# A change to a kernel

A Trainium2 kernel in Tile for eight cores. Each change is traced through the code before it is run; then its result is given, and at the end why.

## The inputs

From the reference program:

~~~python
D_MODEL = 1024
BATCH = 1
SEQ = 128
DEPTH = 2
DEC_BATCH = 1
DEC_SEQ = 512
PAST_LEN = 128
GRID_W = 64
HEAD_DIM = 64
N_HEADS = 8
N_KV_HEADS = 2
ATTN_WIDTH = N_HEADS * HEAD_DIM
KV_WIDTH = N_KV_HEADS * HEAD_DIM
POOL_WIDTH = D_MODEL - ATTN_WIDTH
POOL_WINDOWS = (2, 4, 8, 16)
N_POOL_GROUPS = 4
POOL_GROUP_DIM = POOL_WIDTH // N_POOL_GROUPS
IN_WIDTH = ATTN_WIDTH + 2 * KV_WIDTH + POOL_WIDTH
D_FF = 2816
CONV_WIDTH = 3
Q_BLOCK = 128
ROPE_THETA = 10000.0
EPS = 1e-6
N_MOD = 6
kernel_name = 'hybrid_attn_pool_diffusion_trunk'
_drawn_inputs = setup_float32
def setup_float32(seed: int = 0) -> dict:
    key = jax.random.key(0)
    ks = jax.random.split(key, 24)
    nrm = jax.random.normal
    f32 = jnp.float32
    d = D_MODEL
    return {
        'x_prompt': nrm(ks[0], (BATCH, SEQ, d), f32),
        'x_sample': nrm(ks[1], (DEC_BATCH, DEC_SEQ, d), f32),
        'cache_k': nrm(ks[2], (DEC_BATCH, DEPTH, PAST_LEN, N_KV_HEADS, HEAD_DIM), f32),
        'cache_v': nrm(ks[3], (DEC_BATCH, DEPTH, PAST_LEN, N_KV_HEADS, HEAD_DIM), f32),
        'c': nrm(ks[4], (DEC_BATCH, d), f32),
        'c_ctx': nrm(ks[5], (d,), f32),
        'w_mod': nrm(ks[6], (DEPTH, d, N_MOD * d), f32) * (0.5 * d ** -0.5),
        'b_mod': nrm(ks[7], (DEPTH, N_MOD * d), f32) * 0.01,
        'norm1_g': 1.0 + 0.05 * nrm(ks[8], (DEPTH, d), f32),
        'w_in': nrm(ks[9], (DEPTH, d, IN_WIDTH), f32) * d ** -0.5,
        'q_norm_g': 1.0 + 0.05 * nrm(ks[10], (DEPTH, HEAD_DIM), f32),
        'k_norm_g': 1.0 + 0.05 * nrm(ks[11], (DEPTH, HEAD_DIM), f32),
        'w_pool': nrm(ks[12], (DEPTH, N_POOL_GROUPS, POOL_GROUP_DIM, POOL_GROUP_DIM), f32) * POOL_GROUP_DIM ** -0.5,
        'pool_scale': 1.0 + 0.05 * nrm(ks[13], (DEPTH, POOL_WIDTH), f32),
        'w_out': nrm(ks[14], (DEPTH, d, d), f32) * d ** -0.5,
        'norm2_g': 1.0 + 0.05 * nrm(ks[15], (DEPTH, d), f32),
        'w_up': nrm(ks[16], (DEPTH, d, 2 * D_FF), f32) * d ** -0.5,
        'conv_w': nrm(ks[17], (DEPTH, CONV_WIDTH, 2 * D_FF), f32) * CONV_WIDTH ** -0.5,
        'conv_b': nrm(ks[18], (DEPTH, 2 * D_FF), f32) * 0.01,
        'w_down': nrm(ks[19], (DEPTH, D_FF, d), f32) * D_FF ** -0.5,
        'final_norm_g': 1.0 + 0.05 * nrm(ks[20], (d,), f32),
    }
def setup_float32(seed=0):
    import zlib
    import numpy as np
    out = dict(_drawn_inputs(seed))
    spreads = {}
    factors = {'cache_k': 8.0,
     'cache_v': 6.665,
     'b_mod': 3.696,
     'q_norm_g': 8.0,
     'pool_scale': 3.926,
     'conv_b': 8.0}
    for name, (base, spread) in spreads.items():
        noise = np.random.default_rng([zlib.crc32(name.encode()), seed]).standard_normal(out[name].shape)
        drawn = base * np.exp(spread * noise) if base else spread * noise
        out[name] = __import__('jax').numpy.asarray(drawn.astype(out[name].dtype))
    for name, factor in factors.items():
        out[name] = (out[name] * factor).astype(out[name].dtype)
    return out
def setup_inputs():
    return {k: jnp.asarray(v).astype(jnp.bfloat16) for k, v in setup_float32(0).items()}
~~~

## The kernel

This version passes the check below. Parts that the changes do not touch are left out, as marked.

~~~python
import numpy as np
from concourse import mybir
import concourse.bass as bass
BF = mybir.dt.bfloat16
F32 = mybir.dt.float32
HF = mybir.dt.float16
AF = mybir.ActivationFunctionType
OP = mybir.AluOpType
AX = mybir.AxisListType
PSUM = bass.MemoryType.PSUM
F32R = mybir.dt.float32r
EPS = 1e-6
NT = 640
CH = [(0, 256, 0), (256, 256, 0), (512, 128, 1)]
GROUPS = [list(range(8))]
MW = [128, 128, 96]
def input_shard_spec():
    eight = ("core_a", "core_b", "hbm")
    return {
        "x_sample": (None, None, eight),
        "x_prompt": (None, None, eight),
        "c": (None, eight),
# ... lines 23 to 53 left out
    pb = np.zeros((4, 128, 6, 128), np.float32)
    def band(w, L):
        m = np.zeros((L, L), np.float32)
        for q in range(L):
            lo, hi = max(q - w // 2, 0), min(q + (w - w // 2), L)
            m[lo:hi, q] = 1.0 / (hi - lo)
            m[q, q] -= 1.0
        return m
# ... lines 62 to 73 left out
    def __init__(self, tc, engine):
        self._tc, self._engine = tc, engine
    def __getattr__(self, name):
        call = getattr(self._engine, name)
        def run(*args, **kw):
            return self._tc.keep_in_program_order(call(*args, **kw))
        return run
def kernel(tc, ins, outs):
    nc = tc.nc
    V, S, T = (_InOrder(tc, e) for e in (nc.vector, nc.scalar, nc.tensor))
    G, SP = _InOrder(tc, nc.gpsimd), nc.sync
# ... lines 85 to 93 left out
    with es:
        cp = es.enter_context(tc.tile_pool(name="const", bufs=1))
        wp = es.enter_context(tc.tile_pool(name="work", bufs=2))
        pm = es.enter_context(tc.tile_pool(name="pm", bufs=4, space=PSUM))
        ps2 = es.enter_context(tc.tile_pool(name="ps2", bufs=2, space=PSUM))
        def ct(shape, dt, name, tag=None):
            return cp.tile(shape, dt, name=name, tag=tag or name)
        def table(name):
            S.preload_act_table_set(name)
        def tab(inst):
            return inst
        def scoped(label):
            def deco(fn):
                def run(*a):
                    tag = "_".join(str(v) for v in a if isinstance(v, int))
                    with nc.named_scope(f"{label}_{tag}"):
                        return fn(*a)
                return run
            return deco
        chain = {"after": None, "prev": [], "depth": 2}
        sync = mybir.DependencyInfo(mybir.DependencyClass.Sync, mybir.DependencyReason.DATA)
        def load(out, in_):
            d = SP.dma_start(out=out, in_=in_)
            if chain["after"] is not None:
                tc.add_manual_dep(d.ins, chain["after"].ins.name, sync, reason="later load")
                depth = chain["depth"]
                if len(chain["prev"]) >= depth:
                    tc.add_manual_dep(d.ins, chain["prev"][-depth].ins.name, sync, reason="few loads in flight")
                chain["prev"].append(d)
# ... lines 123 to 132 left out
        def load_wmod(l, j0, j1):
            load(out=wmod[l][:, j0 * 1024:j1 * 1024], in_=ins["w_mod"][l][:, j0 * 1024:j1 * 1024])
# ... lines 135 to 143 left out
        win = [ct([128, 8, 512], BF, "win0")]
        wup = [ct([128, 8, 704], BF, "wup0")]
# ... lines 146 to 151 left out
        vuc_t = ct([128, 2, 128], BF, "vuc")
# ... lines 153 to 158 left out
        def load_qk(l):
            w = ins["w_in"][l].rearrange("(k p) f -> p k f", p=128)
            load(out=win[l][:, :, 0:64], in_=w[:, :, bass.ds(pid * 64, 64)])
            load(out=win[l][:, :, 64:128], in_=w[:, :, bass.ds(kvh * 64 + 512, 64)])
        def load_vu(l):
            w = ins["w_in"][l].rearrange("(k p) f -> p k f", p=128)
            load(out=win[l][:, :, 128:192], in_=w[:, :, bass.ds(kvh * 64 + 640, 64)])
            load(out=win[l][:, :, 192:256], in_=w[:, :, bass.ds(pid * 64 + 768, 64)])
        def load_kv_all(l):
            w = ins["w_in"][l].rearrange("(k p) f -> p k f", p=128)
            load(out=win[l][:, :, 256:512], in_=w[:, :, 512:768])
        def load_out(l):
            w = ins["w_out"][l]
            load(out=wo1[l][64:128, :, :], in_=w[0:512, :].rearrange("(r c) n -> c r n", c=64))
            load(out=wo2[l][:], in_=w[512:1024, :].rearrange("(g d) n -> d g n", d=128))
            load(out=wpl[l][:], in_=ins["w_pool"][l].rearrange("g c d -> c g d"))
        def load_up(l):
            w = ins["w_up"][l].rearrange("(k p) f -> p k f", p=128)
            for h in range(2):
                for k in (0, 4):
                    load(out=wup[l][:, k:k + 4, h * 352:h * 352 + 352], in_=w[:, k:k + 4, bass.ds(pid * 352 + h * 2816, 352)])
        def load_down(l):
            load(out=wdn[l][:, 0:2, :], in_=ins["w_down"][l, 0:256, :].rearrange("(k p) f -> p k f", p=128))
            load(out=wdn[l][0:96, 2, :], in_=ins["w_down"][l, 256:352, :])
# ... lines 183 to 188 left out
        def load_rest(l):
            load_kv_all(l)
# ... lines 191 to 199 left out
        X = ct([128, NT], F32, "X")
        kT = [ct([65, 640], HF, f"kT{l}") for l in range(2)]
        kTp = [ct([65, 128], HF, f"kTp{l}") for l in range(2)]
        qT = [ct([65, NT], HF, f"qT{l}") for l in range(2)]
        vu = [ct([128, 5, 192], HF, f"vu{l}") for l in range(2)]
        nmp = ct([128, 5, 65], HF, "nmp")
        Z = [ct([128, 514], HF, f"Z{m}") for m in range(6)]
        Zp = [ct([128, 130], HF, f"Zp{m}") for m in range(6)]
        def init_rest():
            V.memset(nmp[:], 0.0)
            for m in range(6):
                V.memset(Z[m][:, 0:514:513], 0.0)
                V.memset(Zp[m][:, 0:130:129], 0.0)
            for l in range(2):
                V.memset(kT[l][64:65, :], 1.0)
                V.memset(kTp[l][64:65, :], 1.0)
                V.memset(vu[l][:, :, 0:64], 1.0)
                V.memset(vuc_t[:, l, 0:64], 1.0)
        def per_chunk(fn):
            return [fn(ci, c) for ci, c in enumerate(CH)]
        mod_r = [ct([128, 8, 4], F32, "modr0"), ct([128, 8, 8], F32, "modr1"), ct([128, 8, 12], F32, "modr2")]
        mix_r = [per_chunk(lambda ci, c: ct([128, 8, c[1]], HF, f"mixr_{ci}"))] * 2
        ag2_r = [per_chunk(lambda ci, c: ct([128, 8, c[1]], HF, f"ag2r_{ci}"))] * 2
        ag2_q = [per_chunk(lambda ci, c: ct([8, c[1]], F32R, f"ag2q_{ci}"))] * 2
        dn_r = [per_chunk(lambda ci, c: ct([128, 8, c[1]], HF, f"dnr_{ci}"))] * 2
        ag1_q = per_chunk(lambda ci, c: ct([8, c[1]], F32R, f"ag1q_{ci}"))
        fin_b = per_chunk(lambda ci, c: ct([128, 4 * (c[1] // 128) * 130], F32, f"finr_{ci}"))
        ag1_r = [fin_b[ci][:, 0:4 * W].bitcast(HF).rearrange("p (r w) -> p r w", r=8) for ci, (t0, W, s) in enumerate(CH)]
        fin_r = [fin_b[ci][:].rearrange("p (r w) -> p r w", r=8) for ci, (t0, W, s) in enumerate(CH)]
        shared = [t[:] for t in mod_r]
        for grp in (mix_r[0], ag2_r[0], ag2_q[0], dn_r[0], ag1_q, fin_b):
            shared += [t[:] for t in grp]
        cc = es.enter_context(tc.collective(replica_groups=GROUPS, shared_outs=shared, sems=42))
        sems = iter(cc.sems)
        def ag(dst, src):
            sem = next(sems)
            inc = cc.remote_dma_broadcast_einops(dst[:], src, remote_sem=sem, repeat="R p f -> S p R f")
            cc.wait_inc(sem, inc, acquire=[dst[:]])
        def ag_row(dst, src):
            sem = next(sems)
            inc = cc.remote_dma_broadcast_einops(dst[:], src, remote_sem=sem, repeat="R p f -> S (R p) f")
            cc.wait_inc(sem, inc, acquire=[dst[:]])
        def a2a(dst, src):
            sem = next(sems)
            inc = cc.remote_dma_broadcast_einops(dst[:], src, remote_sem=sem, rearrange="R p S f -> S p R f")
            cc.wait_inc(sem, inc, acquire=[dst[:]])
        def mm(out, lhsT, rhs, k, n):
            return T.matmul(out, lhsT, rhs, start=(k == 0), stop=(k == n - 1))
        def bank(name="acc"):
            return pm.tile([128, 512], F32, name=name, tag="acc")
# ... lines 250 to 253 left out
        p = bank()
        mm(p[:, 0:2], csil[:], ident[0:2, 0:2], 0, 1)
        sT = ct([128, 2], HF, "sT")
        V.tensor_copy(sT[:], p[:, 0:2])
        ovT = ct([128, 19], F32, "ovT")
        m = [ct([128, 6, 2], F32, f"m{l}") for l in range(2)]
        @scoped('mod_send')
        def mod_send(l, j0, j1, i):
            n = j1 - j0
            pj = bank()
            for r in range(8):
                for j in range(n):
                    c = (r * n + j) * 2
                    o = (j0 + j) * 1024 + r * 128
                    mm(pj[:, c:c + 2], wmod[l][:, o:o + 128], sT[:], 0, 1)
            ms = wp.tile([128, 8, 12], F32, name="ms", tag="ms")
            V.tensor_copy(ms[:, :, 0:2 * n], pj[:, 0:16 * n].rearrange("p (r f) -> p r f", r=8))
            a2a(mod_r[i], ms[:, :, 0:2 * n])
        @scoped('mod_recv')
        def mod_recv(l, j0, j1, i):
            n = j1 - j0
            red = wp.tile([128, 12], F32, name="red", tag="red")
            V.tensor_reduce(red[:, 0:2 * n], mod_r[i][:].rearrange("p r f -> p f r"), AX.X, OP.add)
            V.tensor_tensor(
                m[l][:, j0:j1, :],
                red[:, 0:2 * n].rearrange("p (j s) -> p j s", s=2),
                ovT[:, 6 * l + j0:6 * l + j1].unsqueeze(2).to_broadcast([128, n, 2]),
                OP.add,
            )
        G1 = [ct([128, 2], F32, f"G1{l}") for l in range(2)]
        G2 = [ct([128, 2], F32, f"G2{l}") for l in range(2)]
        def prep_ov():
            p = bank()
            mm(p[:, 0:19], ov[:], ident[0:19, 0:19], 0, 1)
            V.tensor_copy(ovT[:], p[:, 0:19])
# ... lines 289 to 292 left out
        @scoped('prep_att')
        def prep_att(l):
            V.tensor_scalar(cosg[l][:], trig[:, 0:512], ovT[:, 17 + l:18 + l], None, OP.mult)
            V.tensor_scalar(permg[l][:], perm, ovT[:, 17 + l:18 + l], None, OP.mult)
        @scoped('prep_crk')
        def prep_crk(l):
            p = bank()
            mm(p[0:64, 0:128], crk[l], ident, 0, 1)
            V.tensor_copy(kT[l][0:64, 0:128], p[0:64, 0:128])
# ... lines 302 to 304 left out
        def prep_pool(l):
            if l == 0:
                p = bank()
                mm(p[:, 0:8], psr[:], ident[0:8, 0:8], 0, 1)
                V.tensor_copy(pscT[:], p[:, 0:8])
            G.tensor_copy(weff[l][64:128, :, :], wo1[l][64:128, :, :])
            wos[l] = wp.tile([128, 4, 128], HF, name="wos", tag="wos", bufs=1)
            for g in range(4):
                G.tensor_scalar(wos[l][:, g, :], wo2[l][:, g, :], pscT[:, 4 * l + g:4 * l + g + 1], None, OP.mult)
        def prep_out(l):
# ... lines 315 to 317 left out
            wplT[l] = wp.tile([128, 4, 128], HF, name="wplT", tag="wplT", bufs=1)
# ... lines 319 to 330 left out
            yield
        def mcol(mt):
            return (mt // 3) * 352 + (mt % 3) * 128
        @scoped('prep_cw')
        def prep_cw():
            for mt in range(6):
                w = MW[mt % 3]
                p = bank()
                mm(p[0:w, 0:8], cv[:, mcol(mt):mcol(mt) + w], ident[0:8, 0:8], 0, 1)
                V.tensor_copy(cw[0:w, mt, :], p[0:w, 0:8])
        class Stage:
            def __init__(self, label, gen):
                self.label, self.gen = label, gen
            def __call__(self, n=1):
                out = None
                for _ in range(n):
                    with nc.named_scope(self.label):
                        out = next(self.gen)
                return out
            def rest(self):
                with nc.named_scope(self.label):
                    for _ in self.gen:
                        pass
        def stage(label):
            def deco(fn):
                def make(*a):
                    tag = "_".join(str(v) for v in a if isinstance(v, int))
                    return Stage(f"{label}_{tag}", fn(*a))
                return make
            return deco
        PREP_OUT = stage('prep_out')(prep_out)
        def warm(n):
            p = bank("warm")
            for _ in range(n):
                T.matmul(p[:], ident, trig[:, 0:512], start=True, stop=True)
        @stage('P')
        def P(l, ci, h):
            t0, W, s = CH[ci]
            def vu_tile(j):
                jt = t0 // 128 + j
                p = bank("pvu")
                for k in range(8):
                    mm(p[:, 0:128], h[:, k, j * 128:(j + 1) * 128], win[l][:, k, 128:256], k, 8)
                if s:
                    V.tensor_copy(vu[l][:, jt, 64:192], p[:, 0:128])
                else:
                    S.activation(vu[l][:, jt, 64:192], p[:, 0:128], AF.Copy)
            p = bank("pqk")
            for k in range(8):
                mm(p[:, 0:W], win[l][:, k, 0:128], h[:, k, :], k, 8)
            y = wp.tile([128, W], HF, name="y", tag=f"y{W}")
            if s:
                V.tensor_copy(y[:], p[:, 0:W])
            else:
                S.activation(y[:], p[:, 0:W], AF.Copy)
            sq = wp.tile([128, W], BF, name="sq", tag=f"sq{W}")
            V.tensor_tensor(sq[:], y[:], y[:], OP.mult)
            yield
            vu_tile(0)
            yield
            pms = bank("pms")
            mm(pms[:, 0:W], blk, sq[:], 0, 1)
            ln = wp.tile([128, W], F32, name="ln", tag=f"ln{W}")
            rs = wp.tile([128, W], HF, name="rs", tag=f"rs{W}")
            S.activation(ln[:], pms[:, 0:W], AF.Ln, bias=eps_t[:])
            S.activation(rs[:], ln[:], AF.Exp, bias=lnb[:], scale=-0.5)
            t1 = wp.tile([128, W], HF, name="t1", tag=f"t1{W}")
            if s == 0:
                prot = bank("prot")
                mm(prot[:, 0:W], permg[l][:], y[:], 0, 1)
                t2 = wp.tile([128, W], HF, name="t2", tag=f"t2{W}")
                V.tensor_tensor(t1[:], y[:], cosg[l][:, t0:t0 + W], OP.mult)
                V.tensor_tensor(t2[:], prot[:, 0:W], trig[:, 512 + t0:512 + t0 + W], OP.mult)
                V.tensor_tensor(t1[:], t1[:], t2[:], OP.add)
                kd = kT[l][0:64, 128 + t0:128 + t0 + W]
            else:
                V.tensor_scalar(t1[:], y[:], ovT[:, 17 + l:18 + l], None, OP.mult)
                kd = kTp[l][0:64, 0:W]
            V.tensor_tensor(kd, t1[64:128, :], rs[64:128, :], OP.mult)
            V.tensor_tensor(qT[l][0:64, t0:t0 + W], t1[0:64, :], rs[0:64, :], OP.mult)
            yield
            if s == 0:
                vu_tile(1)
                yield
            else:
                p = bank("pkv")
                for k in range(8):
                    mm(p[:, 0:256], h[:, k, :], win[l][:, k, 256:512], k, 8)
                kv = wp.tile([128, 256], F32, name="kv", tag="kv", bufs=1)
                S.activation(kv[:], p[:, 0:256], AF.Copy)
                yield
                kvo = wp.tile([128, 256], BF, name="kvo", tag="kvo", bufs=1)
                ksq = wp.tile([128, 128], F32, name="ksq", tag="ksq", bufs=1)
                kss = wp.tile([128, 2], F32, name="kss", tag="kss")
                for hh in range(2):
                    S.activation(ksq[:, hh * 64:hh * 64 + 64], kv[:, hh * 64:hh * 64 + 64], AF.Square, accum_out=kss[:, hh:hh + 1])
                S.activation(kss[:], kss[:], AF.Ln, bias=eps_t[:], scale=1.0 / 64)
                S.activation(kss[:], kss[:], AF.Exp, scale=-0.5)
                G.tensor_copy(kvo[:, 128:256], kv[:, 128:256])
                for hh in range(2):
                    V.scalar_tensor_tensor(kvo[:, hh * 64:hh * 64 + 64], kv[:, hh * 64:hh * 64 + 64], kss[:, hh:hh + 1], kgb[l], OP.mult, OP.mult)
                SP.dma_start(out=outs[2][0, l].rearrange("t h d -> t (h d)"), in_=kvo[:, 0:128])
                SP.dma_start(out=outs[3][0, l].rearrange("t h d -> t (h d)"), in_=kvo[:, 128:256])
                yield
        @stage('ATT')
        def ATT(l, ci):
            t0, W, s = CH[ci]
            nq = W // 128
            nk = 640 if s == 0 else 128
            nkt = nk // 128
            keys = kT[l] if s == 0 else kTp[l]
            for j in range(nq):
                jt = t0 // 128 + j
                sc = ps2.tile([128, 640], F32, name="sc", tag="wide")
                q = qT[l][0:64, jt * 128:(jt + 1) * 128]
                T.matmul(sc[:, 0:min(nk, 512)], q, keys[0:64, 0:min(nk, 512)], start=True, stop=True)
                if nk > 512:
                    T.matmul(sc[:, 512:640], q, keys[0:64, 512:640], start=True, stop=True)
                V.tensor_reduce(nmp[:, jt, 64:65], sc[:, 0:nk], AX.X, OP.max, negate=True)
                yield
            pn = bank("pn")
            for j in range(nq):
                jt = t0 // 128 + j
                T.matmul(pn[0:65, j * 128:(j + 1) * 128], nmp[:, jt, :], ident, start=True, stop=True)
            if ci == 1:
                V.tensor_copy(qT[l][64:65, t0:t0 + W], pn[64:65, 0:W])
            else:
                S.activation(qT[l][64:65, t0:t0 + W], pn[64:65, 0:W], AF.Copy)
            yield
            PT = wp.tile([128, nkt, W], HF, name="PT", tag=f"PT{s}", bufs=2 - s)
            qa = qT[l][0:65, t0:t0 + W]
            for j0 in range(0, nkt, 2):
                n = min(2, nkt - j0)
                p = bank("pst")
                for j in range(j0, j0 + n):
                    T.matmul(p[:, (j - j0) * W:(j - j0 + 1) * W], keys[0:65, j * 128:(j + 1) * 128], qa, start=True, stop=True)
                S.activation(PT[:, j0:j0 + n, :], p[:, 0:n * W].rearrange("p (j w) -> p j w", w=W), AF.Exp)
                yield
            po = bank("po")
            for j in range(nkt):
                if s == 0:
                    vv = vuc[l][:, 0:128] if j == 0 else vu[l][:, j - 1, 0:128]
                else:
                    vv = vu[l][:, 4, 0:128]
                mm(po[:, 0:W], vv, PT[:, j, :], j, nkt)
            rec = wp.tile([128, W], F32, name="rec", tag=f"rec{W}")
            V.reciprocal(rec[64:128, :], po[0:64, 0:W])
            V.tensor_tensor(msgs[ci][64:128, :], po[64:128, 0:W], rec[64:128, :], OP.mult)
            ag(mix_r[l][ci], msgs[ci][:])
            yield
        msgs = [ct([128, W], HF, f"msg{ci}") for ci, (t0, W, s) in enumerate(CH)]
        @stage('POOL')
        def POOL(l, ci):
            t0, W, s = CH[ci]
            pp = bank("pp")
            for j in range(W // 128):
                jt = t0 // 128 + j
                if s:
                    srcs = [(4, 5)]
                else:
                    srcs = [(jt, 0 if jt == 0 else 2 if jt == 3 else 1)]
                    if jt > 0:
                        srcs.append((jt - 1, 3))
                    if jt < 3:
                        srcs.append((jt + 1, 4))
                for i, (sj, b) in enumerate(srcs):
                    mm(pp[0:64, j * 128:(j + 1) * 128], vu[l][:, sj, 128:192], ptab[:, b, :], i, len(srcs))
            if s:
                V.tensor_copy(msgs[ci][0:64, :], pp[0:64, 0:W])
            else:
                S.activation(msgs[ci][0:64, :], pp[0:64, 0:W], AF.Copy)
            yield
        @stage('SQ')
        def SQ(ci, dstq):
            t0, W, s = CH[ci]
            xq = wp.tile([128, W], BF, name="xq", tag=f"xq{W}")
            if s:
                V.tensor_tensor(xq[:], X[:, t0:t0 + W], X[:, t0:t0 + W], OP.mult)
            else:
                S.activation(xq[:], X[:, t0:t0 + W], AF.Square)
            yield
            pq = bank("pq")
            mm(pq[0:1, 0:W], ones_c[:], xq[:], 0, 1)
            qr = wp.tile([1, W], F32R, name="qr", tag=f"qr{W}")
            last = V.tensor_copy(qr[:], pq[0:1, 0:W]) if s else S.activation(qr[:], pq[0:1, 0:W], AF.Copy)
            ag_row(dstq, qr[:])
            yield last
        @stage('H')
        def H(ci, Gs, sh, dst, dstq):
            t0, W, s = CH[ci]
            pr = bank("pr")
            mm(pr[:, 0:W], ones8[:], dstq[:], 0, 1)
            ln = wp.tile([128, W], F32, name="rln", tag=f"ln{W}")
            rb = wp.tile([128, W], F32, name="rb", tag=f"rec{W}")
            S.activation(ln[:], pr[:, 0:W], AF.Ln, bias=eps_t[:], scale=1.0 / 1024)
            S.activation(rb[:], ln[:], AF.Exp, scale=-0.5)
            yield
            xs = wp.tile([128, W], F32, name="xs", tag=f"xs{W}")
            V.scalar_tensor_tensor(xs[:], X[:, t0:t0 + W], Gs[:, s:s + 1], rb[:], OP.mult, OP.mult)
            hs = wp.tile([128, W], HF, name="hs", tag=f"hs{W}")
            last = V.tensor_scalar(hs[:], xs[:], sh[:, s:s + 1], None, OP.add)
            ag(dst, hs[:])
            yield last
        @stage('O')
        def O(l, ci):
            t0, W, s = CH[ci]
            p = bank("po2")
            for k in range(8):
                mm(p[:, 0:W], weff[l][:, k, :], mix_r[l][ci][:, k, :], k, 8)
            V.scalar_tensor_tensor(X[:, t0:t0 + W], p[:, 0:W], m[l][:, 2, s:s + 1], X[:, t0:t0 + W], OP.mult, OP.add)
            yield
        C0 = [ct([128, 640], HF, f"C0_{mt}") for mt in range(6)]
        act = [ct([128, NT], HF, f"act{i}") for i in range(3)]
        first_u = []
        @stage('U')
        def U(l, ci):
            t0, W, s = CH[ci]
            h = ag2_r[l][ci]
            o = 512 if s else 0
            a, b = (0, W) if s else (0, 255) if t0 == 0 else (255, 512)
            n = b - a
            def finish(i):
                w = MW[i]
                sl = wp.tile([128, 264], HF, name="sl", tag="sl")
                S.activation(sl[0:w, 0:n], C0[i][0:w, o + a:o + b], AF.Silu)
                E = V if i == 2 or s else G
                E.tensor_tensor(act[i][0:w, o + a:o + b], sl[0:w, 0:n], C0[3 + i][0:w, o + a:o + b], OP.mult)
            for i in range(3):
                w = MW[i]
                for half in range(2):
                    mt = half * 3 + i
                    p = bank("pu")
                    for k in range(8):
                        first_u.append(mm(p[0:w, 0:W], wup[l][:, k, mcol(mt):mcol(mt) + w], h[:, k, :], k, 8))
                    z = Z[mt] if s == 0 else Zp[mt]
                    zt = t0 if s == 0 else 0
                    S.activation(z[0:w, 1 + zt:1 + zt + W], p[0:w, 0:W], AF.Copy)
                    cc0 = C0[mt][0:w, t0:t0 + W]
                    bias, scale = cw[0:w, mt, 6 + l:7 + l], cw[0:w, mt, 3 * l + 1:3 * l + 2]
                    if half and i == 2:
                        V.tensor_scalar(cc0, z[0:w, 1 + zt:1 + zt + W], scale, bias, OP.mult, OP.add)
                    else:
                        S.activation(cc0, p[0:w, 0:W], AF.Identity, bias=bias, scale=scale)
                    for tap, mm_ in (((0, mt - 3), (0, mt), (2, mt - 3), (2, mt)) if half else ()):
                        zz = Z[mm_] if s == 0 else Zp[mm_]
                        cx = C0[mm_][0:w, o + a:o + b]
                        V.scalar_tensor_tensor(cx, zz[0:w, a + tap:b + tap], cw[0:w, mm_, 3 * l + tap:3 * l + tap + 1], cx, OP.mult, OP.add)
                    if half == 0 and i and not s:
                        finish(i - 1)
                    yield
            for i in range(0 if s else 2, 3):
                finish(i)
            yield
        @stage('D')
        def D(l, ci):
            t0, W, s = CH[ci]
            src = mix_r[l][ci]
            for mp in range(4):
                p = bank("pd")
                for mi in range(2):
                    mo = mp * 2 + mi
                    for k in range(3):
                        w = MW[k]
                        mm(p[:, mi * W:(mi + 1) * W], wdn[l][0:w, k, mo * 128:(mo + 1) * 128], act[k][0:w, t0:t0 + W], k, 3)
                o = src[:, 2 * mp:2 * mp + 2, 0:W]
                i = p[:, 0:2 * W].rearrange("p (m w) -> p m w", w=W)
                if mp % 2:
                    S.activation(o, i, AF.Copy)
                else:
                    V.tensor_copy(o, i)
                if mp == 3:
                    a2a(dn_r[l][ci], src[:, :, 0:W])
                yield
        @stage('R')
        def R(l, ci):
            t0, W, s = CH[ci]
            p = bank("prd")
            for k in range(8):
                mm(p[:, 0:W], ident, dn_r[l][ci][:, k, :], k, 8)
            V.scalar_tensor_tensor(X[:, t0:t0 + W], p[:, 0:W], m[l][:, 5, s:s + 1], X[:, t0:t0 + W], OP.mult, OP.add)
            yield
        @stage('FIN')
        def FIN(ci):
            t0, W, s = CH[ci]
            n = W // 128
            xg = wp.tile([128, W], HF, name="xg", tag=f"hs{W}")
            V.tensor_scalar(xg[:], X[:, t0:t0 + W], ovT[:, 16:17], None, OP.mult)
            xq = wp.tile([128, W], BF, name="xq", tag=f"xq{W}")
            S.activation(xq[:], X[:, t0:t0 + W], AF.Square)
            fm = wp.tile([128, 130], F32, name="fm", tag="fm", bufs=3)
            p = bank("pf")
            pq = bank("pfq")
            for j in range(n):
                mm(p[:, j * 128:(j + 1) * 128], xg[:, j * 128:(j + 1) * 128], ident, 0, 1)
            for j in range(n):
                mm(pq[:, j:j + 1], xq[:, j * 128:(j + 1) * 128], ones_c[:], 0, 1)
            S.activation(fm[:, 0:W // 2].bitcast(HF), p[:, 0:W], AF.Copy)
            V.tensor_copy(fm[:, W // 2:W // 2 + n], pq[:, 0:n])
            ag(fin_r[ci], fm[:, 0:W // 2 + n])
            yield
            fr = fin_r[ci]
            ss = wp.tile([128, 2], F32, name="ss", tag="ss")
            V.tensor_reduce(ss[:, 0:n], fr[:, :, W // 2:W // 2 + n].rearrange("p r n -> p n r"), AX.X, OP.add)
            rr = wp.tile([128, 2], F32, name="rr", tag="rr")
            S.activation(rr[:, 0:n], ss[:, 0:n], AF.Ln, bias=eps_t[:], scale=1.0 / 1024)
            S.activation(rr[:, 0:n], rr[:, 0:n], AF.Exp, scale=-0.5)
            for j in range(n):
                ot = wp.tile([128, 8, 128], BF, name="ot", tag="ot", bufs=5)
                src = fr[:, :, j * 64:(j + 1) * 64].bitcast(HF)
                V.tensor_scalar(ot[:, 0:5, :], src[:, 0:5, :], rr[:, j:j + 1], None, OP.mult)
                S.activation(ot[:, 5:8, :], src[:, 5:8, :], AF.Copy, scale=rr[:, j:j + 1])
                dst = outs[0][0] if s else outs[1][0, t0 + j * 128:t0 + (j + 1) * 128, :]
                SP.dma_start(out=dst, in_=ot[:].rearrange("p r f -> p (r f)"))
            yield
        @stage('ENTRY')
        def ENTRY(ci):
            t0, W, s = CH[ci]
            p = bank("px")
            for j in range(W // 128):
                mm(p[:, j * 128:(j + 1) * 128], xown[:, t0 // 128 + j, :], ident, 0, 1)
            V.tensor_copy(X[:, t0:t0 + W], p[:, 0:W])
            yield
        A1, A2, B = 0, 1, 2
        def h1(l, ci):
            return H(ci, G1[l], m[l][:, 0, :], ag1_r[ci], ag1_q[ci])
        def h2(l, ci):
            return H(ci, G2[l], m[l][:, 3, :], ag2_r[l][ci], ag2_q[l][ci])
        def go(*stages):
            out = None
            for st in stages:
                out = st(2) if st.label[0] in "HS" else st()
            return out
        go(ENTRY(A1), ENTRY(A2), ENTRY(B))
        go(SQ(A1, ag1_q[A1]))
        mod_send(0, 0, 2, 0)
        go(SQ(A2, ag1_q[A2]))
        chain["after"], chain["depth"] = go(SQ(B, ag1_q[B])), 8
        prep_ov()
        load_vu(0)
        load(out=trig[:], in_=d_trig[:, :])
        G.dma_start(out=crk_t[:], in_=ins["cache_k"][0, :, :, 0, :].rearrange("l t d -> t l d"))
        G.dma_start(out=vuc_t[:, :, 64:128], in_=ins["cache_v"][0, :, :, 0, :].rearrange("l t d -> t l d"))
        mod_recv(0, 0, 2, 0)
        V.tensor_scalar(G1[0][:], m[0][:, 1, :], 1.0, ovT[:, 12:13], OP.add, OP.mult)
        last_h = go(h1(0, A1), h1(0, A2), h1(0, B))
        init_rest()
        prep_att(0)
        chain["after"], chain["depth"] = last_h, 3
        load(out=ptab[:], in_=d_pool[bass.ds(pgrp * 128, 128), :].rearrange("p (b t) -> p b t", t=128))
        load_out(0)
        for j in range(2, 6):
            load_wmod(0, j, j + 1)
        load_up(0)
        load_kv_all(0)
        G.dma_start(out=kgb_t[:].rearrange("p l d -> p (l d)"), in_=ins["k_norm_g"].rearrange("l d -> (l d)").partition_broadcast(128))
        G.dma_start(out=psr[:], in_=ins["pool_scale"].rearrange("l (g d) -> (l g) d", d=128))
        pa1 = P(0, A1, ag1_r[A1])
        pa1(4)
        for l in range(2):
            pa2, pb = P(l, A2, ag1_r[A2]), P(l, B, ag1_r[B])
            aa1, aa2, ab = ATT(l, A1), ATT(l, A2), ATT(l, B)
            pa2(2)
            prep_crk(l)
            pa2(2)
            go(POOL(l, A1))
            if l == 0:
                mod_send(0, 2, 6, 1)
                prep_pool(0)
                po = PREP_OUT(0)
            aa1(2)
            aa2(1)
            if l == 0:
                po(1)
            aa1(1)
            aa2(1)
            go(POOL(l, A2))
            aa1(2)
            aa2(1)
            aa1(1)
            aa2(1)
            aa1(1)
            aa2(3)
            if l == 0:
                po(1)
                mod_recv(0, 2, 6, 1)
                V.tensor_scalar(G2[0][:], m[0][:, 4, :], 1.0, ovT[:, 14:15], OP.add, OP.mult)
                prep_cw()
            pb(3)
            ha1, ha2, hb = h2(l, A1), h2(l, A2), h2(l, B)
            sa1, sa2, sb = SQ(A1, ag2_q[l][A1]), SQ(A2, ag2_q[l][A2]), SQ(B, ag2_q[l][B])
            u1, u2, ub = U(l, A1), U(l, A2), U(l, B)
            go(POOL(l, B))
            go(O(l, A1))
            sa1(1)
            ab(1)
            sa1(1)
            go(O(l, A2))
            sa2(1)
            ab(1)
            sa2(1)
            ha1(1)
            ab(1)
            ha1(1)
            ha2(1)
            ab(1)
            ha2(1)
            pb(2)
            u1(1)
            go(O(l, B))
            sb(2)
            if l == 0:
                prep_att(1)
                chain["after"], chain["depth"] = first_u[0], 4
                wmod[1] = ct([128, 6144], BF, "wmod1", "wmod")
                load_wmod(1, 0, 2)
                load_wmod(1, 2, 4)
                load_wmod(1, 4, 6)
                load_down(0)
                wo1.append(ct([128, 8, 128], BF, "wo11", "wo1"))
                wo2.append(ct([128, 4, 128], BF, "wo21", "wo2"))
                wpl.append(ct([128, 4, 128], BF, "wpl1", "wpl"))
                win.append(ct([128, 8, 512], BF, "win1"))
                wup.append(ct([128, 8, 704], BF, "wup1"))
                wdn.append(ct([128, 3, 1024], BF, "wdn1"))
                load_qk(1)
                load_vu(1)
                load_out(1)
                load_kv_all(1)
            u1(1)
            hb(1)
            table("silu_and_others")
            hb(1)
            u1(4)
            u2(1)
            u1(1)
            u2(5)
            if l == 0:
                prep_pool(1)
            d1, d2, db = D(l, A1), D(l, A2), D(l, B)
            ub(1)
            u2(1)
            ub(3)
            d1(1)
            ub(1)
            d1(1)
            ub(1)
            d1(2)
            ub(1)
            table("natural_log_exp_and_others")
            d2(4)
            if l == 0:
                mod_send(1, 0, 6, 2)
                sa1, sa2, sb = SQ(A1, ag1_q[A1]), SQ(A2, ag1_q[A2]), SQ(B, ag1_q[B])
                ha1, ha2, hb = h1(1, A1), h1(1, A2), h1(1, B)
                go(R(l, A1))
                sa1(1)
                db(2)
                sa1(1)
                go(R(l, A2))
                sa2(1)
                db(1)
                sa2(1)
                ha1(1)
                mod_recv(1, 0, 6, 2)
                V.tensor_scalar(G1[1][:], m[1][:, 1, :], 1.0, ovT[:, 13:14], OP.add, OP.mult)
                ha1(1)
                db(1)
                V.tensor_scalar(G2[1][:], m[1][:, 4, :], 1.0, ovT[:, 15:16], OP.add, OP.mult)
                ha2(2)
                po = PREP_OUT(1)
                po(2)
                pa1 = P(1, A1, ag1_r[A1])
                pa1(2)
                go(R(l, B))
                sb(1)
                pa1(2)
                sb(1)
                last_h = hb(2)
                chain["after"], chain["depth"] = last_h, 4
                load_up(1)
                load_down(1)
            else:
                f = [FIN(ci) for ci in (A1, A2, B)]
                go(R(l, A1))
                db(4)
                go(f[A1], R(l, A2), f[A2], f[A1], R(l, B), f[B], f[A2], f[B])
~~~

## The check

Each version is built for the chip and then run in the instruction-level simulator with its race detector on. The run must end, and the outputs must be finite and agree with the reference within bounds. A version can fail by a data race, a semaphore race, a deadlock, NaN or inf, wrong values, a read of memory that it has not written, or a refusal by the build. The simulator fills memory that was never written with NaN and refuses most reads of bytes that still belong to an earlier tile. Tile gives a tile its slot at its first write; tiles of one tag take their slots in the order in which the code first writes them, while other ready work may be reordered; a deadlock over slots is found when the kernel is built. The race detector takes semaphore waits and drains, with what follows from them, as order. Queue order serves between TensorE's matmuls and transposes, except in the row-tile case below; on another engine it does not order a compute instruction's write after an earlier compute instruction's read, whatever the distance. It also counts as data races, when nothing orders them, two engines on one PSUM bank and 32-partition quadrant, reads included; two matmuls from different row tiles of one tiling mode into one bank and quadrant; and two Pool instructions in which different Q7 cores both read or both write the same 16 partitions, the cores being counted from each operand's start partition. A wait on an engine's compute instruction covers its earlier compute instructions. Most reads of SBUF or PSUM bytes last written under another tensor's name are refused, padding included.

## Change 1, to the kernel above

~~~diff
--- before.py
+++ after.py
@@ -210,21 +210,21 @@
             for m in range(6):
                 V.memset(Z[m][:, 0:514:513], 0.0)
                 V.memset(Zp[m][:, 0:130:129], 0.0)
-            for l in range(2):
-                V.memset(kT[l][64:65, :], 1.0)
-                V.memset(kTp[l][64:65, :], 1.0)
-                V.memset(vu[l][:, :, 0:64], 1.0)
-                V.memset(vuc_t[:, l, 0:64], 1.0)
+        def init_att(l):
+            V.memset(kT[l][64:65, :], 1.0)
+            V.memset(kTp[l][64:65, :], 1.0)
+            V.memset(vu[l][:, :, 0:64], 1.0)
+            V.memset(vuc_t[:, l, 0:64], 1.0)
         def per_chunk(fn):
             return [fn(ci, c) for ci, c in enumerate(CH)]
         mod_r = [ct([128, 8, 4], F32, "modr0"), ct([128, 8, 8], F32, "modr1"), ct([128, 8, 12], F32, "modr2")]
         mix_r = [per_chunk(lambda ci, c: ct([128, 8, c[1]], HF, f"mixr_{ci}"))] * 2
-        ag2_r = [per_chunk(lambda ci, c: ct([128, 8, c[1]], HF, f"ag2r_{ci}"))] * 2
+        ag2_r = [per_chunk(lambda ci, c: ct([128, 8, c[1] + 2], HF, f"ag2r_{ci}"))] * 2
         ag2_q = [per_chunk(lambda ci, c: ct([8, c[1]], F32R, f"ag2q_{ci}"))] * 2
         dn_r = [per_chunk(lambda ci, c: ct([128, 8, c[1]], HF, f"dnr_{ci}"))] * 2
         ag1_q = per_chunk(lambda ci, c: ct([8, c[1]], F32R, f"ag1q_{ci}"))
         fin_b = per_chunk(lambda ci, c: ct([128, 4 * (c[1] // 128) * 130], F32, f"finr_{ci}"))
-        ag1_r = [fin_b[ci][:, 0:4 * W].bitcast(HF).rearrange("p (r w) -> p r w", r=8) for ci, (t0, W, s) in enumerate(CH)]
+        ag1_r = [fin_b[ci][:, 0:4 * (W + 2)].bitcast(HF).rearrange("p (r w) -> p r w", r=8) for ci, (t0, W, s) in enumerate(CH)]
         fin_r = [fin_b[ci][:].rearrange("p (r w) -> p r w", r=8) for ci, (t0, W, s) in enumerate(CH)]
         shared = [t[:] for t in mod_r]
         for grp in (mix_r[0], ag2_r[0], ag2_q[0], dn_r[0], ag1_q, fin_b):
@@ -377,7 +377,7 @@
                     S.activation(vu[l][:, jt, 64:192], p[:, 0:128], AF.Copy)
             p = bank("pqk")
             for k in range(8):
-                mm(p[:, 0:W], win[l][:, k, 0:128], h[:, k, :], k, 8)
+                mm(p[:, 0:W], win[l][:, k, 0:128], h[:, k, 0:W], k, 8)
             y = wp.tile([128, W], HF, name="y", tag=f"y{W}")
             if s:
                 V.tensor_copy(y[:], p[:, 0:W])
@@ -415,7 +415,7 @@
             else:
                 p = bank("pkv")
                 for k in range(8):
-                    mm(p[:, 0:256], h[:, k, :], win[l][:, k, 256:512], k, 8)
+                    mm(p[:, 0:256], h[:, k, 0:W], win[l][:, k, 256:512], k, 8)
                 kv = wp.tile([128, 256], F32, name="kv", tag="kv", bufs=1)
                 S.activation(kv[:], p[:, 0:256], AF.Copy)
                 yield
@@ -473,8 +473,10 @@
                 else:
                     vv = vu[l][:, 4, 0:128]
                 mm(po[:, 0:W], vv, PT[:, j, :], j, nkt)
+            ln = wp.tile([128, W], F32, name="aln", tag=f"ln{W}")
             rec = wp.tile([128, W], F32, name="rec", tag=f"rec{W}")
-            V.reciprocal(rec[64:128, :], po[0:64, 0:W])
+            S.activation(ln[64:128, :], po[0:64, 0:W], AF.Ln)
+            S.activation(rec[64:128, :], ln[64:128, :], AF.Exp, scale=-1.0)
             V.tensor_tensor(msgs[ci][64:128, :], po[64:128, 0:W], rec[64:128, :], OP.mult)
             ag(mix_r[l][ci], msgs[ci][:])
             yield
@@ -515,22 +517,34 @@
             last = V.tensor_copy(qr[:], pq[0:1, 0:W]) if s else S.activation(qr[:], pq[0:1, 0:W], AF.Copy)
             ag_row(dstq, qr[:])
             yield last
+        @stage('XS')
+        def XS(ci, Gs, sh, dst):
+            t0, W, s = CH[ci]
+            hs = wp.tile([128, W + 2], HF, name="hs", tag=f"hs{W}")
+            V.tensor_copy(hs[:, W:W + 2].bitcast(F32), sh[:, s:s + 1])
+            last = V.tensor_scalar(hs[:, 0:W], X[:, t0:t0 + W], Gs[:, s:s + 1], None, OP.mult)
+            ag(dst, hs[:])
+            yield last
         @stage('H')
-        def H(ci, Gs, sh, dst, dstq):
+        def H(ci, dst, dstq):
             t0, W, s = CH[ci]
             pr = bank("pr")
             mm(pr[:, 0:W], ones8[:], dstq[:], 0, 1)
             ln = wp.tile([128, W], F32, name="rln", tag=f"ln{W}")
-            rb = wp.tile([128, W], F32, name="rb", tag=f"rec{W}")
+            rb = wp.tile([128, W], HF, name="rb", tag=f"rb{W}")
             S.activation(ln[:], pr[:, 0:W], AF.Ln, bias=eps_t[:], scale=1.0 / 1024)
             S.activation(rb[:], ln[:], AF.Exp, scale=-0.5)
             yield
-            xs = wp.tile([128, W], F32, name="xs", tag=f"xs{W}")
-            V.scalar_tensor_tensor(xs[:], X[:, t0:t0 + W], Gs[:, s:s + 1], rb[:], OP.mult, OP.mult)
-            hs = wp.tile([128, W], HF, name="hs", tag=f"hs{W}")
-            last = V.tensor_scalar(hs[:], xs[:], sh[:, s:s + 1], None, OP.add)
-            ag(dst, hs[:])
-            yield last
+            for k0 in (0, 4):
+                for a in (k0, k0 + 2):
+                    V.tensor_tensor(dst[:, a:a + 2, 0:W], dst[:, a:a + 2, 0:W], rb[:].unsqueeze(1).to_broadcast([128, 2, W]), OP.mult)
+                for k in range(k0, k0 + 4):
+                    hk, shk = dst[:, k, 0:W], dst[:, k, W:W + 2].bitcast(F32)
+                    if k % 2 and s == 0:
+                        S.activation(hk, hk, AF.Identity, bias=shk)
+                    else:
+                        V.tensor_scalar(hk, hk, shk, None, OP.add)
+            yield
         @stage('O')
         def O(l, ci):
             t0, W, s = CH[ci]
@@ -539,6 +553,7 @@
                 mm(p[:, 0:W], weff[l][:, k, :], mix_r[l][ci][:, k, :], k, 8)
             V.scalar_tensor_tensor(X[:, t0:t0 + W], p[:, 0:W], m[l][:, 2, s:s + 1], X[:, t0:t0 + W], OP.mult, OP.add)
             yield
+        A1, A2, B = 0, 1, 2
         C0 = [ct([128, 640], HF, f"C0_{mt}") for mt in range(6)]
         act = [ct([128, NT], HF, f"act{i}") for i in range(3)]
         first_u = []
@@ -561,7 +576,7 @@
                     mt = half * 3 + i
                     p = bank("pu")
                     for k in range(8):
-                        first_u.append(mm(p[0:w, 0:W], wup[l][:, k, mcol(mt):mcol(mt) + w], h[:, k, :], k, 8))
+                        first_u.append(mm(p[0:w, 0:W], wup[l][:, k, mcol(mt):mcol(mt) + w], h[:, k, 0:W], k, 8))
                     z = Z[mt] if s == 0 else Zp[mt]
                     zt = t0 if s == 0 else 0
                     S.activation(z[0:w, 1 + zt:1 + zt + W], p[0:w, 0:W], AF.Copy)
@@ -575,10 +590,10 @@
                         zz = Z[mm_] if s == 0 else Zp[mm_]
                         cx = C0[mm_][0:w, o + a:o + b]
                         V.scalar_tensor_tensor(cx, zz[0:w, a + tap:b + tap], cw[0:w, mm_, 3 * l + tap:3 * l + tap + 1], cx, OP.mult, OP.add)
-                    if half == 0 and i and not s:
+                    if half == 0 and i and ci == A2:
                         finish(i - 1)
                     yield
-            for i in range(0 if s else 2, 3):
+            for i in range(2 if ci == A2 else 0, 3):
                 finish(i)
             yield
         @stage('D')
@@ -650,11 +665,14 @@
                 mm(p[:, j * 128:(j + 1) * 128], xown[:, t0 // 128 + j, :], ident, 0, 1)
             V.tensor_copy(X[:, t0:t0 + W], p[:, 0:W])
             yield
-        A1, A2, B = 0, 1, 2
         def h1(l, ci):
-            return H(ci, G1[l], m[l][:, 0, :], ag1_r[ci], ag1_q[ci])
+            return H(ci, ag1_r[ci], ag1_q[ci])
         def h2(l, ci):
-            return H(ci, G2[l], m[l][:, 3, :], ag2_r[l][ci], ag2_q[l][ci])
+            return H(ci, ag2_r[l][ci], ag2_q[l][ci])
+        def x1(l, ci):
+            return XS(ci, G1[l], m[l][:, 0, :], ag1_r[ci])()
+        def x2(l, ci):
+            return XS(ci, G2[l], m[l][:, 3, :], ag2_r[l][ci])()
         def go(*stages):
             out = None
             for st in stages:
@@ -668,13 +686,21 @@
         prep_ov()
         load_vu(0)
         load(out=trig[:], in_=d_trig[:, :])
+        ha1, ha2, hb = h1(0, A1), h1(0, A2), h1(0, B)
+        ha1(1)
+        mod_recv(0, 0, 2, 0)
+        V.tensor_scalar(G1[0][:], m[0][:, 1, :], 1.0, ovT[:, 12:13], OP.add, OP.mult)
+        x1(0, A1)
+        x1(0, A2)
+        last_h = x1(0, B)
         G.dma_start(out=crk_t[:], in_=ins["cache_k"][0, :, :, 0, :].rearrange("l t d -> t l d"))
         G.dma_start(out=vuc_t[:, :, 64:128], in_=ins["cache_v"][0, :, :, 0, :].rearrange("l t d -> t l d"))
-        mod_recv(0, 0, 2, 0)
-        V.tensor_scalar(G1[0][:], m[0][:, 1, :], 1.0, ovT[:, 12:13], OP.add, OP.mult)
-        last_h = go(h1(0, A1), h1(0, A2), h1(0, B))
+        ha2(1)
+        hb(1)
+        prep_att(0)
+        ha1(1)
+        init_att(0)
         init_rest()
-        prep_att(0)
         chain["after"], chain["depth"] = last_h, 3
         load(out=ptab[:], in_=d_pool[bass.ds(pgrp * 128, 128), :].rearrange("p (b t) -> p b t", t=128))
         load_out(0)
@@ -685,7 +711,9 @@
         G.dma_start(out=kgb_t[:].rearrange("p l d -> p (l d)"), in_=ins["k_norm_g"].rearrange("l d -> (l d)").partition_broadcast(128))
         G.dma_start(out=psr[:], in_=ins["pool_scale"].rearrange("l (g d) -> (l g) d", d=128))
         pa1 = P(0, A1, ag1_r[A1])
-        pa1(4)
+        pa1(2)
+        ha2(1)
+        pa1(2)
         for l in range(2):
             pa2, pb = P(l, A2, ag1_r[A2]), P(l, B, ag1_r[B])
             aa1, aa2, ab = ATT(l, A1), ATT(l, A2), ATT(l, B)
@@ -714,32 +742,29 @@
                 po(1)
                 mod_recv(0, 2, 6, 1)
                 V.tensor_scalar(G2[0][:], m[0][:, 4, :], 1.0, ovT[:, 14:15], OP.add, OP.mult)
-                prep_cw()
+            hb(1)
             pb(3)
             ha1, ha2, hb = h2(l, A1), h2(l, A2), h2(l, B)
             sa1, sa2, sb = SQ(A1, ag2_q[l][A1]), SQ(A2, ag2_q[l][A2]), SQ(B, ag2_q[l][B])
             u1, u2, ub = U(l, A1), U(l, A2), U(l, B)
+            go(O(l, A1))
+            x2(l, A1)
+            sa1(1)
             go(POOL(l, B))
-            go(O(l, A1))
-            sa1(1)
-            ab(1)
             sa1(1)
             go(O(l, A2))
+            x2(l, A2)
             sa2(1)
             ab(1)
+            ha1(1)
             sa2(1)
-            ha1(1)
             ab(1)
             ha1(1)
             ha2(1)
-            ab(1)
-            ha2(1)
-            pb(2)
+            if l == 0:
+                prep_cw()
             u1(1)
-            go(O(l, B))
-            sb(2)
             if l == 0:
-                prep_att(1)
                 chain["after"], chain["depth"] = first_u[0], 4
                 wmod[1] = ct([128, 6144], BF, "wmod1", "wmod")
                 load_wmod(1, 0, 2)
@@ -756,11 +781,20 @@
                 load_vu(1)
                 load_out(1)
                 load_kv_all(1)
+            ha2(1)
+            ab(1)
             u1(1)
+            ab(1)
+            pb(1)
+            u1(2)
+            pb(1)
+            go(O(l, B))
+            x2(l, B)
+            sb(2)
+            u1(2)
             hb(1)
             table("silu_and_others")
             hb(1)
-            u1(4)
             u2(1)
             u1(1)
             u2(5)
@@ -775,37 +809,44 @@
             d1(1)
             ub(1)
             d1(2)
+            if l == 0:
+                mod_send(1, 0, 6, 2)
             ub(1)
             table("natural_log_exp_and_others")
             d2(4)
             if l == 0:
-                mod_send(1, 0, 6, 2)
                 sa1, sa2, sb = SQ(A1, ag1_q[A1]), SQ(A2, ag1_q[A2]), SQ(B, ag1_q[B])
                 ha1, ha2, hb = h1(1, A1), h1(1, A2), h1(1, B)
+                prep_att(1)
+                mod_recv(1, 0, 6, 2)
+                V.tensor_scalar(G1[1][:], m[1][:, 1, :], 1.0, ovT[:, 13:14], OP.add, OP.mult)
+                V.tensor_scalar(G2[1][:], m[1][:, 4, :], 1.0, ovT[:, 15:16], OP.add, OP.mult)
                 go(R(l, A1))
+                x1(1, A1)
                 sa1(1)
-                db(2)
+                db(1)
                 sa1(1)
                 go(R(l, A2))
+                x1(1, A2)
                 sa2(1)
                 db(1)
+                ha1(1)
                 sa2(1)
+                db(2)
                 ha1(1)
-                mod_recv(1, 0, 6, 2)
-                V.tensor_scalar(G1[1][:], m[1][:, 1, :], 1.0, ovT[:, 13:14], OP.add, OP.mult)
-                ha1(1)
-                db(1)
-                V.tensor_scalar(G2[1][:], m[1][:, 4, :], 1.0, ovT[:, 15:16], OP.add, OP.mult)
-                ha2(2)
+                ha2(1)
                 po = PREP_OUT(1)
-                po(2)
+                init_att(1)
                 pa1 = P(1, A1, ag1_r[A1])
                 pa1(2)
+                ha2(1)
+                pa1(2)
+                po(1)
                 go(R(l, B))
-                sb(1)
-                pa1(2)
-                sb(1)
-                last_h = hb(2)
+                last_h = x1(1, B)
+                sb(2)
+                po(1)
+                hb(1)
                 chain["after"], chain["depth"] = last_h, 4
                 load_up(1)
                 load_down(1)
~~~

### Trace

1. Hunks in order.
 - `init_rest` loses its per-layer memsets to `init_att(l)`: kT, kTp, vu, vuc_t.
 - `ag2_r` rows grow to `c[1] + 2` fp16. `ag1_r` becomes a view of `4 * (W + 2)` fp32 words of `fin_b`.
 - P and U slice `h[:, k, 0:W]`.
 - ATT replaces `V.reciprocal` by Ln and Exp on ScalarE; `aln` joins tag `ln{W}`.
 - New stage XS sends unnormalised `X*G` plus the shift. H becomes an in-place normalisation of the gathered rows, with new tag `rb{W}`; tag `xs{W}` disappears.
 - `A1, A2, B` move up. U's `finish` calls inside the loop run only for A2.
 - `h1`, `h2`, `x1`, `x2` are defined, and the main sequence is reordered (prep_cw, prep_att(1), mod_send(1), mod_recv(1), ab, pb, u1, db, po).

2. View sizes. For W=256, `fin_b` holds 4·2·130 = 1040 words and the view takes 4·258 = 1032, that is 2064 fp16 = 8·258. For W=128 it holds 520 and the view takes 4·130 = 520 exactly. In bounds. `hs[:]` is `[128, W+2]`, matching `R p f -> S p R f`. `fin_r` shares the same tensor name, so no name change arises.

3. Shift words. `hs[:, W:W + 2].bitcast(F32)` starts at byte 512 or 256. In `dst`, row k starts at k·516 (or k·260) and the shift at +512 (+256): always a multiple of 4, as the Trainium skill's SBUF page requires of an fp32 operand. Is every sent byte written? Columns 0:W by `tensor_scalar` and W:W+2 by `tensor_copy`, so yes. Could the fp32 halves look like fp16 NaN? The low half of a shift may, but only as bytes being carried: every arithmetic read either stops at W or bitcasts back to F32. The printed code gives no arithmetic on them as fp16. A checker that inspected DMA data by dtype would be the one risk left here.

4. FIN's `xg` shares tag `hs{W}` at W elements and reads only those it writes. Space: `rb` adds 2·(512+256) = 1536 B, removed `xs` frees 2·(1024+512) = 3072 B, and buffer rows add under 200 B. The total falls.

5. Semaphores, with `sems=42`. Per layer: mix 3, XS twice 6, SQ twice 6, dn 3 = 18, so 36; plus mod 3 and fin 3 = 42. H no longer draws, XS draws in its place. All cores run the same order, so each name pairs up.

6. Does sending before the SQ gather let a remote write hit rows still being read? Previously H waited on all cores' squares first. For `x1(1, A1)`: X comes from `R(0, A1)`, which needs `dn_r` from every core. A core sends that at `if mp == 3: a2a(...)`, behind its D matmuls. P(0,·) matmuls that read `ag1_r`, including pkv at the second-last `pb(1)`, precede D on TensorE, whose matmuls complete in program order by the Trainium skill's TensorE page. The H writes and shift reads precede those P matmuls by data dependence. Closed.

7. `x2(1, ci)` into `ag2_r`: it follows `O(1, ci)`, which needs mix from all cores. Each sends mix after ATT(1) matmuls, later on TensorE than U(0)'s reads. `x1(1, B)` follows `go(R(l, B))`, also after all P(0,B). FIN into `fin_b` follows R(1), after P(1). The q buffers are sent after O or R, after their `ones8` readers. Layer-1 mix writes follow h from all cores, hence all received `dn_r` pieces; D's source has been read. Closed.

8. H in place. `rb[:].unsqueeze(1).to_broadcast([128, 2, W])` matches `dst[:, a:a+2, 0:W]`. The trips a=0,2, then k=0..3, then a=4,6, k=4..7 cover all eight rows. Odd k goes to S for s=0, even to V; bias and scalar are fp32 `[128,1]`. The reads of dst follow the wait acquired in XS: x1 precedes every second H step, and in the middle A1 `x2` precedes `ha1(1)` twice. Numerically (X·G)·rb + shift is the former formula with two more fp16 roundings of about 5e-4.

9. ATT's Ln. `po[0:64]` is a sum of exponentials with the maximum subtracted, about 1 or more and at most 640 or so; Ln is finite and Exp(-ln) is the reciprocal. Output partitions 64:128 from input 0:64 is the same shift the reciprocal made. V reads `po[64:128]` only after `rec`, so S and V do not meet in that bank. `aln` writes and reads only 64:128.

10. Generator counts.
 - U has 7 yields. u1: 1+1+2+2 = 6 before `table("silu_and_others")`, then 1. For A1 the three `finish` calls sit in trip 7, after the table switch. u2: 1+5+1 = 7. ub: 1+3+1+1+1 = 7.
 - ab: four single steps for ATT's 4, after `POOL(l, B)` has filled `msgs[2]`.
 - pb: 3+1+1 = 5. db: 1+1+2 = 4. po: 1+1. pa1: 2+2.
 - SQ and H each get 2; layer-1 hb takes its second at the loop's `hb(1)` before `pb(3)`, which reads those rows.

11. Does delaying A1's finish harm act or C0? u1 finishes columns 0:255; the interleaved u2 step writes 256:512 of C0_0. D(A1) needs column 255, from u2's finish, and `d1` begins after `u2(1)`. Closed.

12. Moved producers. `prep_cw` precedes the first `u1(1)`; `prep_ov` and trig precede `prep_att(0)`; `prep_att(1)` precedes P(1). `init_att(0)` precedes P(0,A1), and `init_att(1)` precedes P(1,A1) and ATT(1). G1[1], G2[1] follow `mod_recv(1,...)`, which follows `mod_send(1,...)`. `first_u[0]` exists after the u1 step before the chain. cosg and permg declarations are left out.

13. Slots. `rb256` is held by ha1 and ha2 at once at the start: two buffers, and the third allocation comes after both second steps. `ln{W}` is consumed inside its step. The loads gated by `first_u[0]` now precede layer 0's kvo output in code, but that matmul needs neither `ha2` nor pb; no cycle.

14. Weighing: the riskiest new access is the early remote write of `x1(1, ci)` over `ag1_r`. It is closed by `if mp == 3: a2a(dn_r[l][ci], ...)`, behind TensorE order. The remaining doubt is the fp32 shift carried in fp16 rows, and rounding. The forecast is that the version passes.

Verdict before the run: it passes the check (chance of passing: 75 in 100).

### Result

The version produced NaN or inf.

~~~text
concourse.bass_interp.WorkerFailure: Worker process crashed during simulation: 1 (exit code 1), 2 (exit code 1), 3 (exit code 1), 4 (exit code 1), 5 (exit code 1), 7 (exit code 1), 8 (exit code 1)
Worker 1 raised bass_rust.NonfiniteError: hs_320 has 2 nan elements, 0.006056201550387597%
(The other workers' errors are in this exception's `raised`, and on stderr.)
~~~

## Trying a fix

Step 3 named this risk: raw fp32 shift words in fp16 rows. `hs_320` has 128·258 = 33024 elements, and 2 of them are 0.006056 percent, so it is a W=256 tile of `XS`, sent by `ag(dst, hs[:])` as fp16. Sender and receiver need F32 words.

~~~diff
--- before.py
+++ after.py
@@ -220,5 +220,7 @@
         mod_r = [ct([128, 8, 4], F32, "modr0"), ct([128, 8, 8], F32, "modr1"), ct([128, 8, 12], F32, "modr2")]
         mix_r = [per_chunk(lambda ci, c: ct([128, 8, c[1]], HF, f"mixr_{ci}"))] * 2
-        ag2_r = [per_chunk(lambda ci, c: ct([128, 8, c[1] + 2], HF, f"ag2r_{ci}"))] * 2
+        ag2_b = per_chunk(lambda ci, c: ct([128, 4 * (c[1] + 2)], F32, f"ag2r_{ci}"))
+        ag2_r = [[t[:].bitcast(HF).rearrange("p (r w) -> p r w", r=8) for t in ag2_b]] * 2
+        ag2_f = [t[:].rearrange("p (r w) -> p r w", r=8) for t in ag2_b]
         ag2_q = [per_chunk(lambda ci, c: ct([8, c[1]], F32R, f"ag2q_{ci}"))] * 2
         dn_r = [per_chunk(lambda ci, c: ct([128, 8, c[1]], HF, f"dnr_{ci}"))] * 2
@@ -226,7 +228,8 @@
         fin_b = per_chunk(lambda ci, c: ct([128, 4 * (c[1] // 128) * 130], F32, f"finr_{ci}"))
         ag1_r = [fin_b[ci][:, 0:4 * (W + 2)].bitcast(HF).rearrange("p (r w) -> p r w", r=8) for ci, (t0, W, s) in enumerate(CH)]
+        ag1_f = [fin_b[ci][:, 0:4 * (W + 2)].rearrange("p (r w) -> p r w", r=8) for ci, (t0, W, s) in enumerate(CH)]
         fin_r = [fin_b[ci][:].rearrange("p (r w) -> p r w", r=8) for ci, (t0, W, s) in enumerate(CH)]
         shared = [t[:] for t in mod_r]
-        for grp in (mix_r[0], ag2_r[0], ag2_q[0], dn_r[0], ag1_q, fin_b):
+        for grp in (mix_r[0], ag2_b, ag2_q[0], dn_r[0], ag1_q, fin_b):
             shared += [t[:] for t in grp]
         cc = es.enter_context(tc.collective(replica_groups=GROUPS, shared_outs=shared, sems=42))
@@ -521,7 +524,7 @@
         def XS(ci, Gs, sh, dst):
             t0, W, s = CH[ci]
-            hs = wp.tile([128, W + 2], HF, name="hs", tag=f"hs{W}")
-            V.tensor_copy(hs[:, W:W + 2].bitcast(F32), sh[:, s:s + 1])
-            last = V.tensor_scalar(hs[:, 0:W], X[:, t0:t0 + W], Gs[:, s:s + 1], None, OP.mult)
+            hs = wp.tile([128, W // 2 + 1], F32, name="hs", tag=f"hs{W}")
+            V.tensor_copy(hs[:, W // 2:W // 2 + 1], sh[:, s:s + 1])
+            last = V.tensor_scalar(hs[:, 0:W // 2].bitcast(HF), X[:, t0:t0 + W], Gs[:, s:s + 1], None, OP.mult)
             ag(dst, hs[:])
             yield last
@@ -671,7 +674,7 @@
             return H(ci, ag2_r[l][ci], ag2_q[l][ci])
         def x1(l, ci):
-            return XS(ci, G1[l], m[l][:, 0, :], ag1_r[ci])()
+            return XS(ci, G1[l], m[l][:, 0, :], ag1_f[ci])()
         def x2(l, ci):
-            return XS(ci, G2[l], m[l][:, 3, :], ag2_r[l][ci])()
+            return XS(ci, G2[l], m[l][:, 3, :], ag2_f[ci])()
         def go(*stages):
             out = None
~~~

A pair of finite fp16 values never forms a nonfinite fp32 word, since that would need the upper half's exponent bits all set, and `fm` in FIN already travels this way. Byte counts stay equal: 516 or 260 per row, and the buffers keep their sizes and semaphores. The new risks are the mixed dtypes in tag `hs{W}` and a later race or rounding fault that the early NaN hid. Both look smaller than the fault that is closed. Chance of passing: 82 in 100.

The patched version passed the check.

The run confirms that carrying the words as F32 clears the report and that tag `hs{W}` takes both dtypes; no later fault showed. The patched version was not run on a chip. Each row carries the same bytes as before and H still reads them through fp16 views of the same shape, with the shift bitcast back to F32, so the patch only quiets the check and gives up nothing of the change. No run tested the receiver's F32 views alone, so that the receiver needs them is unproven.

## Why change 1 failed

The rule is that a tile is judged for NaN as numbers of a dtype, here over the whole of `hs` as fp16, even where the bytes are only carried. It comes from the message, whose share counts every element of the tile. The runs do not tell the tile's dtype from that of the read `hs[:]`, which were both fp16. Before the change the shift was added locally by `V.tensor_scalar(hs[:], xs[:], sh[:, s:s + 1], None, OP.add)`, so `hs` held finite fp16 results alone.

On a chip the broadcast would copy those bytes and H would read them back as `bitcast(F32)`, so only the checker objects (not run).

The trace in hindsight. Step 3 went wrong. It raised the exact case, "Could the fp32 halves look like fp16 NaN? The low half of a shift may", then closed it with "only as bytes being carried". It assumed, without checking, that non-finite values count only where arithmetic reads them, a limit that the printed check does not state. It left "A checker that inspected DMA data by dtype" open, and step 14 still forecast a pass.

The printed code gave two signs: `ag(dst, hs[:])` reads the whole HF tile including W:W+2, and FIN, which also mixes widths, declares `fm` as F32 and bitcasts the fp16 part. A count would have settled it: the lower half of an ordinary shift is close to arbitrary mantissa bits, and about one in 32 has all five fp16 exponent bits set, so about four of 128 shifts are expected to look non-finite.

Step 8 also miscounts. Beyond the former single fp16 rounding there are three more, not two: the stored `X*G`, `rb`, and their product. All three remain in the patched version, which passed, so they stay within the bounds. The recounts in steps 2, 4, 5 and 10 hold.

To carry over. When a change packs fp32 words into an fp16 tile that is then read whole, count how often the raw halves are fp16 NaN or inf; declaring the tile F32 and bitcasting the finite fp16 part avoids the report.
